# A change to a kernel

A Trainium2 kernel in raw Bass. Each change is traced through the code before it is run; then its result is given, and at the end why.

## The inputs

From the reference program:

~~~python
D_MODEL = 1024
BATCH = 1
SEQ = 512
DEPTH = 2
CTX_LEN = 256
GRID_W = 64
DEEPNORM_ALPHA = (2.0 * DEPTH) ** 0.25
DEEPNORM_BETA = (8.0 * DEPTH) ** -0.25
LN_EPS = 1e-6
SSD_HEAD_DIM = 64
D_SSD = D_MODEL
SSD_HEADS = D_SSD // SSD_HEAD_DIM
SSD_GROUPS = 4
SSD_HPG = SSD_HEADS // SSD_GROUPS
SSD_STATE = 128
SSD_CHUNK = 128
CONV_W = 5
CONV_CH = D_SSD + 2 * SSD_GROUPS * SSD_STATE
POOL_GROUPS = 4
POOL_CH = D_MODEL // 8
POOL_WINDOWS = (2, 4, 8, 16)
POOL_OUT = D_MODEL // POOL_GROUPS
PEER_HEADS = 8
N_KEYS = 128
N_EXPERTS = N_KEYS * N_KEYS
PEER_TOPK = 16
PEER_QDIM = 256
D_HALF = PEER_QDIM // 2
PEER_BLOCK = 128
COL_B = D_SSD
COL_C = COL_B + SSD_GROUPS * SSD_STATE
COL_DTF = COL_C + SSD_GROUPS * SSD_STATE
COL_DTB = COL_DTF + SSD_HEADS
SCAN_COLS = COL_DTB + SSD_HEADS
COL_Z = SCAN_COLS
COL_POOL = COL_Z + D_SSD
COL_GP = COL_POOL + POOL_GROUPS * POOL_CH
COL_GS = COL_GP + D_MODEL
W_IN_COLS = COL_GS + D_MODEL
~~~

The reference program's inputs, by name, type and shape:

~~~text
x: float32 [1, 512, 1024]
c: float32 [1, 1024]
ctx: float32 [1, 256, 1024]
c_ctx: float32 [1024]
w_mod: float32 [2, 1024, 6144]
b_mod: float32 [2, 6144]
w_in: float32 [2, 1024, 5664]
conv_w: float32 [2, 5, 2048]
conv_b: float32 [2, 2048]
a_log: float32 [2, 2, 16]
dt_bias: float32 [2, 2, 16]
d_skip: float32 [2, 16]
ssd_norm_g: float32 [2, 1024]
w_ssd_out: float32 [2, 1024, 1024]
pool_w: float32 [2, 4, 128, 256]
pool_scale: float32 [2, 1024]
w_o: float32 [2, 1024, 1024]
ln_g: float32 [2, 2, 1024]
ln_b: float32 [2, 2, 1024]
w_q: float32 [2, 1024, 2048]
sub_keys: float32 [2, 8, 2, 128, 128]
u_tab: float32 [2, 16384, 1024]
v_tab: float32 [2, 16384, 1024]
~~~

## The kernel

This version passes the check below. Parts that the changes do not touch are left out, as marked.

~~~python
from contextlib import ExitStack
import numpy as np
import concourse.bass as bass
from concourse import mybir
F32 = mybir.dt.float32
U32 = mybir.dt.uint32
F32R = mybir.dt.float32r
ALU = mybir.AluOpType
ACT = mybir.ActivationFunctionType
AX_X = mybir.AxisListType.X
LATENT, CONTEXT = 0, 1
P = 128
D = 1024
KT = D // P
DEPTH = 2
SEQ, CTX_LEN, GRID_W = 512, 256, 64
# ... lines 17 to 20 left out
GW = HPG * HEAD_DIM
CONV_W = 5
SCAN_TILES = 16
X_TILES, B_TILES = 8, 4
POOL_WINDOWS = (2, 4, 8, 16)
PEER_HEADS, N_KEYS, TOPK = 8, 128, 16
# ... lines 27 to 30 left out
WIDE = 256
PC_CONV, PC_BIAS, PC_SCALE, PC_NORM, PC_N = 0, 80, 96, 104, 112
HR_ALOG, HR_BIAS, HR_SKIP, HR_N = 0, 32, 64, 80
W_SCAN, W_Z, W_POOL, W_GP, W_GS, W_SSD, W_O, W_Q, W_MOD = 0, 8, 12, 14, 18, 22, 26, 30, 38
N_MOD = 6 * D // WIDE
N_WIDE = W_MOD + N_MOD
WIDE_SLOTS = 3
# ... lines 38 to 40 left out
RING = 8
NJ = 2
QUAD = P // NJ
RANKS = 16 // NJ
PAD = 8
NEG = -3.0e38
A_HT, A_XTOK, A_BT, A_CT, A_BTOK, A_ZS, A_HIN, A_SCR, A_ROWS = 0, 4096, 8192, 10240, 12288, 14336, 18432, 24576, 32000
A_TMP = A_HIN + 4096
A_NORM = A_SCR + 2048
# ... lines 50 to 55 stand in the diff
    def __init__(self, k, name):
        self.sem = k.ctx.enter_context(k.nc.semaphore(name))
        self.base = 0
    def at(self, n):
        return self.base + n
    def advance(self, n):
        self.base += n
def setup(nc, ctx, io):
    k = Bag()
    k.nc, k.ctx, k.io, k.wide_plan, k.wide_next = nc, ctx, io, [], 0
    k.used_up = 0
    k.free, k.place, k.sig, k.pre = SBUF_FREE, {}, {}, {}
# ... lines 68 to 73 left out
    k.res = sb("residual", [P, 6, D])
    k.wide = sb("wide_blocks", [P, WIDE_SLOTS, KT, WIDE])
# ... lines 76 to 80 left out
    k.ident = sb("identity", [P, P])
# ... lines 82 to 92 left out
    k.act_a = split("activation_a", A_HT)
    k.act_b = split("activation_b", A_XTOK)
# ... lines 95 to 97 left out
    k.ps = ctx.enter_context(nc.psum_tensor("banks", [P, 8, BANK], F32))
    k.loaded = Signal(k, "loaded")
    k.cols_loaded = Signal(k, "cols_loaded")
# ... lines 101 to 111 left out
    k.h_hi = Signal(k, "h_hi")
    k.h_ready = Signal(k, "h_ready")
# ... lines 114 to 128 left out
    k.consts_set = Signal(k, "consts_set")
# ... lines 130 to 151 left out
    k.pin_copied = Signal(k, "pin_copied")
    k.mixed_ready = Signal(k, "mixed_ready")
    k.gp_proj = Signal(k, "gp_proj")
# ... lines 155 to 157 left out
    k.gs_proj = Signal(k, "gs_proj")
    k.gs_sig = Signal(k, "gs_sig")
# ... lines 160 to 172 left out
        k.sig[name] = Signal(k, name)
    (k.top_ready, k.soft_done, k.picked, k.matched, k.chosen, k.spread, k.idx_ready, k.gate_copied, k.masks_ready,
     k.dots, k.lhs_ready, k.slot_free, k.acc_ready, k.acc_read, k.copy_proj, k.copy_ready) = k.sig.values()
    k.stored = Signal(k, "stored")
# ... lines 177 to 183 left out
    for name in ("turn", "h", "proj", "evac", "pad", "conv", "out"):
        k.pre[name] = Signal(k, "pre_" + name)
# ... lines 186 to 191 stand in the diff
    k.wide_landed = [Signal(k, f"wide_landed{i}") for i in range(WIDE_SLOTS)]
    k.landed = [Signal(k, f"row_landed{i}") for i in range(RING)]
    return k
def carve(k, *sizes):
    out, at = [], 0
# ... lines 197 to 203 left out
def load_wides(k, sp, upto):
    upto = min(upto, len(k.wide_plan))
    while k.wide_next < upto:
        n = k.wide_next
        layer, block = k.wide_plan[n]
        if n >= WIDE_SLOTS:
            sp.wait_ge(k.wide_used.sem, n - WIDE_SLOTS + 1)
        sp.dma_start(k.wide[:, n % WIDE_SLOTS].rearrange("p t c -> p (t c)"),
                     k.io["wide"][layer, block]).then_inc(k.wide_landed[n % WIDE_SLOTS].sem, 16)
        k.wide_next += 1
# ... lines 214 to 223 left out
def cut_wides(k, engine, last, unit=None):
    unit = unit or k.nc.gpsimd
    for n in range(k.next_cut, last + 1):
        for half, rows in enumerate(HALVES):
# ... lines 228 to 237 left out
def signal_used(k, matmul):
    if k.used_up:
        matmul.then_inc(k.wide_used.sem, k.used_up)
        k.used_up = 0
def finish_used(k, pe):
    if k.used_up:
        pe.drain().then_inc(k.wide_used.sem, k.used_up)
        k.used_up = 0
def product(k, pe, out, lhs, rhs, ready=None):
    nc = k.nc
    for kt in range(KT):
        if ready:
            ready(kt)
        if kt == KT // 2 and k.second_half:
            pe.wait_ge(k.wide_cut.sem, k.second_half)
            k.second_half = 0
        (lh, ll), (rh, rl) = lhs(kt), rhs(kt)
        signal_used(k, nc.tensor.matmul(out, lh, rh, start=(kt == 0), stop=False))
        nc.tensor.matmul(out, lh, rl, start=False, stop=False)
        last = nc.tensor.matmul(out, ll, rh, start=False, stop=(kt == KT - 1))
    return last
def turn_tokens(k, pe, NT, tb):
    for kt in range(KT):
        if kt >= 2:
            pe.wait_ge(k.h_hi.sem, k.h_hi.at(kt - 1))
        for t in range(NT):
# ... lines 264 to 284 stand in the diff
    cvec = cvec.rearrange("p (t s) -> p t s", s=2)
    n_blk = 2 * D // WIDE
    k.cut0 = k.next_round = k.next_cut = 0
    mods = more_mods(k, 0, 0, brow, parts, 0, 1, n_blk)
    with nc.Block() as block:
        @block.sync
        def _(sp):
            sp.dma_start(cvec, io["cvec"]).then_inc(k.cols_loaded.sem, 16)
# ... lines 293 to 296 left out
            for dst, src in ((k.ident[:], io["ident"]), (k.tri[:], io["tri"]), (k.iota[:], io["iota"]),
                             (k.fold[:], io["fold"])):
                sp.dma_start(dst, src).then_inc(k.loaded.sem, 16)
            for t in range(2):
                sp.dma_start(k.res[:, t], io["tokens"][t]).then_inc(k.loaded.sem, 16)
# ... lines 302 to 330 left out
def more_mods(k, layer, first, rows, parts, w0, rounds, per, alone=False):
    nc, io = k.nc, k.io
    ready0, used0, bias0, kept0 = k.mod_ready.base, k.mod_used.base, k.mod_bias.base, k.mod_kept.base
# ... lines 334 to 336 left out
    bank = (lambda i: 7) if alone else (lambda i: 6 + i % 2)
# ... lines 338 to 345 left out
        sp.dma_start(io["mods"][layer, :, cut], rows[0:2, 0:span]).then_inc(k.mod_kept.sem, 16)
# ... lines 347 to 402 left out
    v.hraw = r(k.arena[:, A_TMP:A_TMP + 2 * SEQ], 2)
# ... lines 404 to 415 left out
    nc, io = k.nc, k.io
    T = SEQ if stream == 0 else CTX_LEN
    NT, tb = T // P, (2 if stream == 0 else 0)
    v = mixer_views(k)
    upad = v.scr[:, 0:2 * 520].rearrange("p (a b) -> p a b", a=2)
    acc = v.scr[:, 1040:1040 + 1024].rearrange("p (a b) -> p a b", a=2)
    sx = v.scr[:, 2064:2064 + 1024].rearrange("p (a b) -> p a b", a=2)
    dt_parts = v.scr[:, 3088:3088 + T]
    mods = io["mods"][layer, stream]
    n_wide = 12 if full else 8
    last_cut = n_wide - 1
    hT = lambda kt, cut=slice(0, T): (k.act_a[:, kt, cut], k.act_d[:, kt, cut])
# ... lines 428 to 604 left out
        bias = v.hrow[:, HR_BIAS:HR_BIAS + 32].unsqueeze(1).to_broadcast([P, NT, 32])
# ... lines 606 to 649 left out
def stage_states(k, layer, stream, w0=None, rows=True, mod_layer=0, first=0, count=0):
    nc, io = k.nc, k.io
    T = SEQ if stream == 0 else CTX_LEN
    NT = T // P
# ... lines 654 to 658 left out
    kept0 = k.cum_kept.base
# ... lines 660 to 662 left out
    mods = more_mods(k, mod_layer, first, k.gates[:].rearrange("p a c -> p (a c)"), v.scr[:, 3 * D:3 * D + 512], w0, 1, count) if count else None
# ... lines 664 to 742 left out
    nc, io = k.nc, k.io
    T = SEQ if stream == 0 else CTX_LEN
    NT = T // P
# ... lines 746 to 764 left out
    mods = more_mods(k, mod_layer, first, gates[:, 4096 - count * WIDE:4096], k.arena[:, A_BTOK:A_BTOK + 512],
                     w0, 1, count, alone=True)
# ... lines 767 to 961 left out
def norm_root(k, act, stats, n):
    act.wait_ge(k.var_ready.sem, k.var_ready.at(n + 1))
    k.nc.scalar.activation(stats[:, 14:15], stats[:, 13:14], ACT.Sqrt, bias=k.eps[:]).then_inc(k.std_ready.sem, 1)
def output_order(NT):
# ... lines 966 to 972 stand in the diff
    grid = stream == 0
    ROWS, COLS = (SEQ // GRID_W, GRID_W) if grid else (1, CTX_LEN)
# ... lines 975 to 979 left out
    sig = s[:, 3072:3072 + 1024].rearrange("p (a b) -> p a b", a=2)
# ... lines 981 to 986 left out
    SW = COLS + 2 * PAD
# ... lines 988 to 992 left out
    sgs = k.arena[:, A_HIN:A_HIN + 4096].rearrange("p (m c) -> p m c", m=8)
    merged = k.arena[:, A_BT:A_BT + 4096].rearrange("p (m c) -> p m c", m=8)
# ... lines 995 to 1000 stand in the diff
    mods = io["mods"][layer, stream]
# ... lines 1002 to 1013 stand in the diff
                sp.dma_start(dst, src.unsqueeze(0).to_broadcast([P, D])).then_inc(k.loaded.sem, 16)
            load_wides(k, sp, w0 + n_wide + WIDE_SLOTS)
# ... lines 1016 to 1028 stand in the diff
                    k.used_up += 1
            pe.wait_ge(k.pin_copied.sem, k.pin_copied.at(4))
            for m in range(8):
# ... lines 1032 to 1038 stand in the diff
            for m in range(8):
# ... lines 1040 to 1046 stand in the diff
                    finish_used(k, pe)
                pe.wait_ge(k.mixed_ready.sem, k.mixed_ready.at(m // 2 + 1))
                nc.tensor.matmul(k.ps[:, 4 + m % 2, 0:T], pool_w[:, m // 2, (m % 2) * P:(m % 2 + 1) * P],
                                 mixed[:, m // 2, 0:T], start=True, stop=True).then_inc(k.yp_proj.sem, 1)
# ... lines 1051 to 1069 left out
            pe.wait_ge(k.gs_sig.sem, k.gs_sig.at(8))
# ... lines 1071 to 1082 left out
        def _(act):
            def squares(t):
                for g in range(GROUPS):
                    nc.scalar.activation(sig[:, 0, 0:GW], v.zs[:, t, g * GW:(g + 1) * GW], ACT.Square,
# ... lines 1087 to 1099 stand in the diff
                                 scale=1.0 / GW).then_inc(k.rms_ready.sem, 1)
            for m in range(8):
# ... lines 1102 to 1115 stand in the diff
                nc.scalar.activation(k.act_a[:, kt, 0:T], k.ps[:, 6 + kt % 2, 0:T], ACT.Copy,
                                     scale=v.pcols[:, PC_NORM + kt:PC_NORM + kt + 1]).then_inc(k.y_hi.sem, 1)
            for m in range(8):
# ... lines 1119 to 1121 left out
                nc.scalar.copy(k.act_c[:, m, 0:T], merged[:, m, 0:T]).then_inc(k.merged_hi.sem, 1)
# ... lines 1123 to 1128 left out
        @block.vector
        def _(dve):
# ... lines 1131 to 1140 stand in the diff
                dve.drain()
                nc.vector.tensor_copy(pa[:, :, PAD:PAD + COLS], grouped)
                dve.drain()
                src, dst, lo, hi, left, right = pa, pb, 1, SW, 1, 0
                w = 2
                while True:
# ... lines 1147 to 1150 left out
                    src, dst = dst, (pa if dst is pb else pb)
# ... lines 1152 to 1157 left out
                if grid:
                    nc.vector.tensor_copy(ra[:, PAD:PAD + ROWS], box)
                    dve.drain()
                    src, dst, lo, hi, left, right = ra, rb, 1, ROWS + 2 * PAD, 1, 0
# ... lines 1162 to 1218 left out
            for n, (q, t) in enumerate(output_order(NT)):
# ... lines 1220 to 1222 left out
                nc.vector.tensor_tensor(tmp[:, 0:WIDE], k.ps[:, n % 4, 0:WIDE], g1row[:, quarter], ALU.mult).then_inc(k.mix_read.sem, 1)
                dve.drain()
                x = k.res[:, tb + t, quarter]
# ... lines 1226 to 1231 stand in the diff
    for x in (k.pin_copied, k.mixed_ready, k.pin_proj):
        x.advance(4)
    for x in (k.gp_proj, k.gp_sig, k.yp_proj, k.merged0, k.gs_proj, k.gs_sig, k.ys_proj, k.merged1,
              k.yt_turned, k.yt_copied, k.y_hi, k.merged_hi, k.merged_lo, k.xt_ready, k.h_hi, k.h_ready):
# ... lines 1236 to 1244 left out
    e.mixed = v.scr[:, 2048:4096].rearrange("p (g c) -> p g c", g=4)
# ... lines 1246 to 1249 left out
def stage_reload(k, layer):
    nc, io = k.nc, k.io
    NT, ROWS, COLS = SEQ // P, SEQ // GRID_W, GRID_W
# ... lines 1253 to 1255 left out
    mixed, icnt, pool_w = early.mixed, early.icnt, early.pool_w
    SW = COLS + 2 * PAD
# ... lines 1258 to 1264 left out
    part = v.raw_hin[:, 5120:6144].rearrange("p (a c) -> p a c", a=2)
    sig = k.gates
# ... lines 1267 to 1276 left out
                sp.dma_start(sig[:, m], io["pre_gp"][m]).then_inc(k.reloaded[3].sem, 16)
# ... lines 1278 to 1282 left out
                                 io["pre_z"][2 * b + pair].rearrange("p (t c) -> p t c", t=2)).then_inc(k.reloaded[2].sem, 16)
# ... lines 1284 to 1360 left out
    nc, io = k.nc, k.io
    T, NT = CTX_LEN, CTX_LEN // P
# ... lines 1363 to 1442 left out
    nc, io = k.nc, k.io
    T, NT, tb = SEQ, SEQ // P, 2
# ... lines 1445 to 1454 left out
    sgs = k.arena[:, A_HIN:A_HIN + 4096].rearrange("p (m c) -> p m c", m=8)
# ... lines 1456 to 1458 left out
    cols = lambda w, m: (lambda kt: tuple(part[:, kt, (m % 2) * P:(m % 2 + 1) * P] for part in w))
    n_wide = 8
    mods = io["mods"][layer, LATENT]
    P0, G0 = k.reloaded[0].base, k.reloaded[1].base
# ... lines 1463 to 1468 left out
                sp.dma_start(sgs[:, m], io["pre_gs"][m]).then_inc(k.reloaded[1].sem, 16)
# ... lines 1470 to 1584 left out
def peer_views(k, NT):
    v = Bag()
    ring, h2T, scores, lhs, small, spare, pre = carve(k, RING * 2 * D, NT * D, NT * 2048, 8 * QUAD, 2536, D,
# ... lines 1588 to 1590 left out
    v.scores, v.g2, v.lng, v.lnb = scores, spare, k.rows[:, 0], k.rows[:, 1]
# ... lines 1592 to 1597 left out
        v.hT = pre[:, 0:4096].rearrange("p (t c) -> p t c", t=KT)
        v.upad = pre[:, 4096:5136].rearrange("p (a c) -> p a c", a=2)
        v.acc = pre[:, 5136:6160].rearrange("p (a c) -> p a c", a=2)
# ... lines 1601 to 1604 left out
    else:
        v.hT = k.rows[:].rearrange("p a (b c) -> p (a b) c", c=CTX_LEN)
        v.upad = spare[:, 0:2 * (CTX_LEN + 4)].rearrange("p (a c) -> p a c", a=2)
        v.acc = pre[:, 0:512].rearrange("p (a c) -> p a c", a=2)
        v.stage = pre[:, 512:576].rearrange("p (a c) -> p a c", a=1)
# ... lines 1610 to 1615 stand in the diff
    at = [0]
    b0 = {name: s.base for name, s in k.sig.items()}
# ... lines 1618 to 1646 left out
        for half in range(2):
# ... lines 1648 to 1670 left out
        nc.scalar.activation(raw, tv, ACT.Exp, bias=nmax, accum_out=esum).then_inc(k.soft_done.sem, 1)
# ... lines 1672 to 1718 left out
def weave(*threads):
    heads = [[next(g, None), n, g] for n, g in enumerate(threads)]
    while True:
        live = [h for h in heads if h[0] is not None]
        if not live:
            return
        first = min(live, key=lambda h: (h[0], h[1]))
        first[0] = next(first[2], None)
def stage_peer(k, layer, stream, w0, last_stage, ahead=False):
    nc, io = k.nc, k.io
    T = SEQ if stream == 0 else CTX_LEN
    NT, tb = T // P, (2 if stream == 0 else 0)
# ... lines 1731 to 1735 left out
    mods = io["mods"][layer, stream]
    UNITS = NT * PEER_HEADS
# ... lines 1738 to 1745 stand in the diff
    ld, r0 = k.loaded.base, k.landed[0].base
    start = {s: s.base for s in (k.xt_ready, k.h_ready, k.q_proj, k.q_copied, k.s_proj, k.s_copied)}
# ... lines 1748 to 1753 left out
    FIRST, REST, STEP = 6.0, 8.0, 2.0 * NT
# ... lines 1755 to 1758 left out
    ROW = 2.6
    dot_at = lambda g: FIRST + 22.0 + ROW * g
# ... lines 1761 to 1763 left out
    kept0 = [x.base for x in k.pre_kept]
    PRE_SCAN = X_TILES + B_TILES if short else SCAN_TILES
    Z_ITEMS, FIRST_Z = 8, 1 + PRE_SCAN
    ITEMS = FIRST_Z if short else FIRST_Z + Z_ITEMS + 20
    of_item = lambda e: (e - 1) // 2
    keep_of = lambda e: 2 + e % 2 if e == 0 or e >= FIRST_Z else (e - 1) % 2
    kept_before = lambda e: sum(1 for x in range(e) if keep_of(x) == keep_of(e))
# ... lines 1771 to 1776 stand in the diff
            sp.dma_start(v.keys, io["keys"][layer]).then_inc(k.loaded.sem, 16)
            if ahead:
                sp.dma_start(v.modh, io["mods"][ahead_layer, ahead_stream, 0:2 * D].rearrange("(a t p) -> p a t", a=2, p=P),
                             allow_slow_non_contiguous=True).then_inc(k.cols_loaded.sem, 16)
                sp.dma_start(v.pcols, io["pcols"][ahead_layer, :, 0:96]).then_inc(k.cols_loaded.sem, 16)
                sp.dma_start(v.wdt, io["w_dt"][ahead_layer]).then_inc(k.cols_loaded.sem, 16)
            load_wides(k, sp, w0 + PEER_HEADS + WIDE_SLOTS)
            def rows_in():
                for dst, src in ((v.g2, mods[5 * D:6 * D]), (v.lng, io["ln_g"][layer, 1]), (v.lnb, io["ln_b"][layer, 1])):
                    sp.dma_start(dst, src.unsqueeze(0).to_broadcast([P, D])).then_inc(k.loaded.sem, 16)
# ... lines 1787 to 1789 left out
            if ahead:
                for e in range(ITEMS):
# ... lines 1792 to 1794 left out
                    if e == 0:
                        dst, src = io["pre_dt"][:, 0:AN * 32], v.stage[:, 0, 0:AN * 32]
                    elif z < 0:
                        dst, src = io["pre_scan"][e - 1, :, 0:AT], v.acc[:, (e - 1) % 2]
                    else:
                        m = z - Z_ITEMS
                        dst = (io["pre_z"][z] if m < 0 else io["pre_pool"][m] if m < 4 else
                               io["pre_gp"][m - 4] if m < 12 else io["pre_gs"][m - 12])
                        src = v.stage[:, e % 2]
# ... lines 1804 to 1810 stand in the diff
                for i in range(RING):
                    sp.wait_ge(k.landed[i].sem, r0 + 16 * (SEL // RING))
                early = reload_views(k)
                for g in range(4):
                    sp.dma_start(early.mixed[:, g], io["pre_pool"][g]).then_inc(k.early_in.sem, 16)
                sp.dma_start(early.icnt, io["icnt_grid"].unsqueeze(0).to_broadcast([P, 4, SEQ])).then_inc(k.early_in.sem, 16)
                for dst, src in ((early.hrow, io["hrows"][0:1].to_broadcast([P, HR_N])),
                                 (early.dt, io["pre_dt"].rearrange("p (t c) -> p t c", c=32)),
                                 (early.pcols, io["pcols"][0]), (early.pool_w, io["pool_w"][0])):
                    sp.dma_start(dst, src).then_inc(k.early_in.sem, 16)
                sp.wait_ge(k.early_in.sem, 9 * 16)
            sp.wait_ge(k.loaded.sem, ld + 64)
            if last_stage:
                for t in range(NT):
                    sp.wait_ge(k.stored.sem, k.stored.at(t + 1))
                    sp.dma_start(io["out"][t * P:(t + 1) * P], k.res[:, tb + t]).then_inc(k.mods_stored.sem, 16)
# ... lines 1827 to 1850 left out
        def _(dve):
            def queries():
                yield 0.0
                rest = [k.res[:, tb + NT - late + i] for i in range(late)]
                for i in range(late):
                    norm_sums(k, dve, rest[i], v.late_stats[i])
                for i in range(late):
                    norm_rows(k, dve, rest[i], v.late_stats[i], first_g, first_b, i).then_inc(k.normed.sem, 1)
                for i, (m, lo, hi) in enumerate(passes):
                    yield score_at(i) + (0.2 if i < HEAD else 1.0 if NT == 2 else 4.0)
                    dve.wait_ge(k.s_proj.sem, nth(k.s_proj, i + 1))
                    dst = v.scores.rearrange("p (t c) -> p t c", t=NT)[:, lo:hi, m * P:(m + 1) * P]
                    nc.vector.tensor_copy(dst, k.ps[:, 5 + i % 2, lo * P:hi * P].rearrange("p (t c) -> p t c", c=P)) \
                        .then_inc(k.s_copied.sem, 1)
            def project():
                yield PRE
                dve.wait_ge(k.cols_loaded.sem, k.cols_loaded.at(48))
                nc.vector.tensor_scalar(v.modh[:, 1], v.modh[:, 1], 1.0, None, ALU.add).then_inc(k.consts_set.sem, 1)
                yield item_at(1) + 0.5
                dve.wait_ge(k.pre["evac"].sem, pre0["evac"] + 1)
                nc.vector.memset(v.upad, 0.0).then_inc(k.pre["pad"].sem, 1)
                for m in range(PRE_SCAN):
                    yield item_at(m + 2) + 1.5
                    dve.wait_ge(k.pre["evac"].sem, pre0["evac"] + m + 2)
                    if m >= 2:
                        dve.wait_ge(k.pre_kept[m % 2].sem, kept0[m % 2] + 16 * (m // 2))
                    a = v.acc[:, m % 2]
                    for j in range(CONV_W):
                        tap = v.pcols[:, PC_CONV + m * CONV_W + j:PC_CONV + m * CONV_W + j + 1]
                        u = v.upad[:, m % 2, j:j + AT]
                        if j == 0:
                            last = nc.vector.tensor_scalar(a, u, tap, None, ALU.mult)
                        else:
                            yield item_at(m + 2) + 1.5 + j
# ... lines 1885 to 1890 stand in the diff
                x = k.res[:, tb + t]
                a = 2 * (t % 2)
                wsum = v.scores[:, t * 2048:t * 2048 + D]
# ... lines 1894 to 1898 left out
                dve.drain().then_inc(k.stored.sem, 1)
            def retrieve():
# ... lines 1901 to 1914 left out
                for u in range(UNITS):
# ... lines 1916 to 1940 left out
                        if n == 12 and u + 2 < UNITS:
                            c.weigh(dve, u + 2)
# ... lines 1943 to 1949 stand in the diff
                yield 0.0
                for kt in range(KT):
                    act.wait_ge(k.xt_ready.sem, nth(k.xt_ready, kt // 4 + 1))
                    nc.scalar.activation(v.h2T[:, kt, 0:P], k.ps[:, 2 + kt // 4, kt % 4 * P:(kt % 4 + 1) * P], ACT.Identity,
                                         bias=k.nextmod[:, 0, kt:kt + 1], scale=k.nextmod[:, 1, kt:kt + 1]) \
                        .then_inc(k.h_ready.sem, 1)
                    if kt % 4 == 3 and kt // 4 < late:
                        norm_root(k, act, v.late_stats[kt // 4], kt // 4)
                def query(i):
                    m, lo, hi = passes[i]
                    act.wait_ge(k.q_proj.sem, nth(k.q_proj, i + 1))
                    if i >= 2:
                        act.wait_ge(k.s_proj.sem, nth(k.s_proj, i - 1))
                    cut = slice(lo * P, hi * P)
                    nc.scalar.copy(v.qT[:, i % 2, cut], k.ps[:, 2 + i % 2, cut]).then_inc(k.q_copied.sem, 1)
                for i in range(HEAD):
                    yield proj_at(i) + 0.4
                    query(i)
                for kt in range(KT):
                    yield REST + STEP / KT * (kt + 1) + 0.2
                    act.wait_ge(k.xt_ready.sem, nth(k.xt_ready, kt + 3))
                    nc.scalar.activation(v.h2T[:, kt, P:T], k.ps[:, kt % 2, 0:T - P], ACT.Identity,
                                         bias=k.nextmod[:, 0, kt:kt + 1], scale=k.nextmod[:, 1, kt:kt + 1]) \
                        .then_inc(k.h_ready.sem, 1)
                for i in range(HEAD, N):
                    yield proj_at(i) + lasts(i) + 0.5
                    query(i)
            def project():
# ... lines 1978 to 1992 left out
                for e in range(ITEMS):
# ... lines 1994 to 1997 left out
                    if z >= 0 and e >= FIRST_Z + 1:
                        act.wait_ge(k.pre_kept[keep_of(e)].sem, kept0[keep_of(e)] + 16 * kept_before(e))
                    if e == 0:
                        nc.scalar.copy(v.stage[:, 0, 0:AN * 32], bank[:, 0:AN * 32]).then_inc(k.pre["out"].sem, 1)
                        act.drain().then_inc(k.pre["evac"].sem, 1)
                    elif z < 0:
# ... lines 2004 to 2008 left out
                        nc.scalar.copy(v.upad[:, m % 2, 2:2 + AT], bank).then_inc(k.pre["evac"].sem, 1)
                        yield item_at(e + 1) + 8.0
                        smooth(m)
                    else:
# ... lines 2013 to 2018 stand in the diff
                        n = (t * NJ + j) * 2 + half
                        yield copy_at(n) + 2.0
                        act.wait_ge(k.copy_proj.sem, k.copy_proj.at(n + 1))
                        if t >= 1:
                            act.wait_ge(k.dots.sem, b0["dots"] + t * PEER_HEADS * RANKS)
                        nc.scalar.copy(k.copies[:, j, half * BANK:(half + 1) * BANK],
                                       k.ps[:, 4 + (n % 2 if t and two_banks else 0)]).then_inc(k.copy_ready.sem, 1)
            def retrieve():
                yield FIRST + 6.0
                c.softmax(act, 0)
                yield FIRST + 12.5
                c.take_gates(act, 0)
                yield from copies(0)
                yield FIRST + 13.0 + 8.0
                c.softmax(act, 1)
                for u in range(UNITS):
                    t = u // PEER_HEADS
                    for q in range(RANKS):
                        g = u * RANKS + q
                        yield dot_at(2 * g + 1) + 1.4
                        act.wait_ge(k.dots.sem, b0["dots"] + g + 1)
                        a = (g * NJ) % 32
                        nc.scalar.activation(c.gel[:, a:a + NJ], c.act_in[:, a:a + NJ], ACT.Gelu_apprx_tanh)
                        if q == 0:
                            act.wait_ge(k.masks_ready.sem, b0["masks_ready"] + u + 1)
                        if g >= 4:
                            act.wait_ge(k.slot_free.sem, b0["slot_free"] + g - 3)
                        act.drain()
                        for j in range(NJ):
                            last = nc.scalar.activation(v.lhs[:, g % 4, j], c.masked[:, q * NJ + j], ACT.Copy,
                                                        scale=c.gel[:, a + j:a + j + 1])
                        last.then_inc(k.lhs_ready.sem, 1)
                        if q == 2 and u + 1 < UNITS:
                            c.take_gates(act, u + 1)
                        if q == 5 and u + 2 < UNITS:
                            c.softmax(act, u + 2)
                    if u % PEER_HEADS == PEER_HEADS - 1 and t + 1 < NT:
                        yield from copies(t + 1)
# ... lines 2057 to 2063 stand in the diff
                def score(i):
                    m, lo, hi = passes[i]
# ... lines 2066 to 2131 left out
            def project():
# ... lines 2133 to 2155 left out
                for e in range(1, ITEMS):
# ... lines 2157 to 2164 left out
                    for half in range(2):
                        for kt in range(KT) if 0 <= z < Z_ITEMS else range(half * 4, half * 4 + 4):
# ... lines 2167 to 2173 left out
                            else:
                                last = nc.tensor.matmul(k.ps[:, 5 + e % 2, 0:AT], w[:, kt, (e - 1) % 2 * P:((e - 1) % 2 + 1) * P],
                                                        v.hT[:, kt], start=(kt == 0), stop=(kt == KT - 1))
                            signal_used(k, last)
                    last.then_inc(k.pre["proj"].sem, 1)
# ... lines 2179 to 2184 stand in the diff
                if t == 1 and ahead and short:
                    pe.wait_ge(k.pre["evac"].sem, pre0["evac"] + ITEMS)
                for j in range(NJ):
                    for half in range(2):
# ... lines 2189 to 2201 left out
            def retrieve():
                yield FIRST + 11.0
                c.spread(pe, 0)
                yield from copies(0)
                for u in range(UNITS):
                    t = u // PEER_HEADS
                    a = 2 * (t % 2)
                    first, final = u % PEER_HEADS == 0, u % PEER_HEADS == PEER_HEADS - 1
                    if first and t == 1:
                        pe.wait_ge(k.q_copied.sem, nth(k.q_copied, N))
                    if first and t >= 2:
                        pe.wait_ge(k.acc_read.sem, k.acc_read.at(t - 1))
                    for q in range(RANKS):
                        g = u * RANKS + q
                        yield dot_at(2 * g + 1) + 2.4
                        pe.wait_ge(k.lhs_ready.sem, b0["lhs_ready"] + g + 1)
                        for half in range(2):
                            for j in range(NJ):
                                mm = nc.tensor.matmul(
                                    k.ps[j * QUAD:(j + 1) * QUAD, a + half], v.lhs[:, g % 4, j],
                                    v.ring[:, (g * NJ + j) % RING, D + half * BANK:D + (half + 1) * BANK],
                                    start=(first and q == 0), stop=(final and q == RANKS - 1), skip_group_check=True)
                        mm.then_inc(k.slot_free.sem, 1)
                        if q == 0 and u + 1 < UNITS:
                            c.spread(pe, u + 1)
                    if final:
# ... lines 2228 to 2240 stand in the diff
                            ("out", ITEMS)):
            k.pre[name].advance(count)
    k.xt_ready.advance(KT + 2)
    k.h_ready.advance(2 * KT)
# ... lines 2245 to 2262 left out
def build(nc, io):
    with ExitStack() as ctx:
        k = setup(nc, ctx, io)
        plan = k.wide_plan
        blocks = lambda layer, *spans: [(layer, b) for a, z in spans for b in range(a, z)]
        queries = (W_Q, W_MOD)
        mixer = ((W_SCAN, W_POOL), (W_POOL, W_GP), (W_GS, W_SSD), (W_GP, W_GS), (W_SSD, W_Q))
# ... lines 2270 to 2276 stand in the diff
        w = stage_outputs(k, CONTEXT, False, w, 0, 20, 4)
        w = stage_merge(k, 0, CONTEXT, w)
        w = stage_peer(k, 0, CONTEXT, w, False, ahead=True)
# ... lines 2280 to 2283 left out
        w = stage_peer(k, 0, LATENT, w, False, ahead=True)
        stage_return(k, 1)
        stage_states(k, 1, CONTEXT, rows=False)
# ... lines 2287 to 2293 stand in the diff
    return w.reshape(KT, P, n, WIDE).transpose(2, 1, 0, 3).reshape(n, P, KT * WIDE)
def inverse_counts(length, win):
# ... lines 2296 to 2298 left out
def kernel(x, c, ctx, c_ctx, w_mod, b_mod, w_in, conv_w, conv_b, a_log, dt_bias, d_skip,
# ... lines 2300 to 2302 left out
    A = np.asarray
    w_in = A(w_in)
    wide = np.empty((DEPTH, N_WIDE, P, KT * WIDE), np.float32)
# ... lines 2306 to 2312 left out
    cols = lambda a: A(a).reshape(DEPTH, -1, P).transpose(0, 2, 1)
# ... lines 2314 to 2337 left out
    io = {}
    for name, a in arrays.items():
        arrays[name] = np.ascontiguousarray(a)
        io[name] = nc.dram_tensor(f"in_{name}", a.shape, F32, kind="ExternalInput").ap()
    io["mods"] = nc.dram_tensor("mod_rows", (DEPTH, 2, 6 * D), F32, kind="Internal").ap()
    for name, tiles in (("pre_scan", SCAN_TILES), ("pre_z", 8), ("pre_pool", 4), ("pre_gp", 8), ("pre_gs", 8), ("pre_part", 8)):
        io[name] = nc.dram_tensor(name, (tiles, P, SEQ), F32, kind="Internal").ap()
    io["cum"] = nc.dram_tensor("cum_rows", (4, 32, P), F32, kind="Internal").ap()
    io["pre_dt"] = nc.dram_tensor("pre_dt", (P, P), F32, kind="Internal").ap()
# ... lines 2347 to 2350 left out
~~~

## The check

Each version is built for the chip and then run in the instruction-level simulator with its race detector on. The run must end, and the outputs must be finite and agree with the reference within bounds. A version can fail by a data race, a semaphore race, a deadlock, NaN or inf, wrong values, a read of memory that it has not written, or a refusal by the build. The simulator fills memory that was never written with NaN and refuses most reads of bytes that still belong to an earlier tile.

## Change 1, to the kernel above

~~~diff
--- before.py
+++ after.py
@@ -50,6 +50,8 @@
 ARENA = A_ROWS + PC_N + HR_N + KT * 32 + 16 + 4 * 288 + 480 - 200
 PRE_WORDS = {2: 7200 + 96, 4: 512 + 64 + 16 + 96 + 256}
 PRE_BLOCKS = {2: 22, 4: 6}
+HALF_BLOCKS, HALF_Z = 10, 0
+HALF = SEQ // 2
 class Bag:
     pass
 class Signal:
@@ -186,6 +188,11 @@
     k.pre_kept = [Signal(k, f"pre_kept{i}") for i in range(4)]
     k.reloaded = [Signal(k, f"reloaded{i}") for i in range(4)]
     k.early_in = Signal(k, "early_in")
+    k.half_turned = Signal(k, "half_turned")
+    k.half_h = Signal(k, "half_h")
+    k.half_proj = Signal(k, "half_proj")
+    k.half_out = Signal(k, "half_out")
+    k.half_kept = [Signal(k, f"half_kept{i}") for i in range(2)]
     k.pooled = Signal(k, "pooled")
     k.part_ready = Signal(k, "part_ready")
     k.part_kept = [Signal(k, f"part_kept{i}") for i in range(2)]
@@ -264,21 +271,21 @@
             last = k.nc.tensor.transpose(k.ps[:, kt % 2, t * P:(t + 1) * P],
                                          k.res[:, tb + t, kt * P:(kt + 1) * P], k.ident[:])
         last.then_inc(k.xt_ready.sem, 1)
-def modulate(k, act, v, T):
+def modulate(k, act, v, T, at=0):
     for kt in range(KT):
         act.wait_ge(k.xt_ready.sem, k.xt_ready.at(kt + 1))
         if kt >= 2:
             act.wait_ge(k.h_ready.sem, k.h_ready.at(kt - 1))
-        for dst, sig in ((k.act_a[:, kt, 0:T], None), (v.hraw[:, kt % 2, 0:T], k.h_hi)):
+        for dst, sig in ((k.act_a[:, kt, at:at + T], None), (v.hraw[:, kt % 2, at:at + T], k.h_hi)):
             op = k.nc.scalar.activation(dst, k.ps[:, kt % 2, 0:T], ACT.Identity,
                                         bias=v.modc[:, 0, kt:kt + 1], scale=v.modc[:, 1, kt:kt + 1])
             if sig:
                 op.then_inc(sig.sem, 1)
-def modulate_rest(k, dve, v, low, T):
+def modulate_rest(k, dve, v, low, T, at=0):
     for kt in range(KT):
         dve.wait_ge(k.h_hi.sem, k.h_hi.at(kt + 1))
-        k.nc.vector.tensor_tensor(low[:, kt, 0:T], v.hraw[:, kt % 2, 0:T], k.act_a[:, kt, 0:T].bitcast(F32),
-                                  ALU.subtract).then_inc(k.h_ready.sem, 1)
+        k.nc.vector.tensor_tensor(low[:, kt, at:at + T], v.hraw[:, kt % 2, at:at + T],
+                                  k.act_a[:, kt, at:at + T].bitcast(F32), ALU.subtract).then_inc(k.h_ready.sem, 1)
 def stage_mods(k):
     nc, io = k.nc, k.io
     cvec, brow, parts = carve(k, KT * 2, 2 * D, 2 * WIDE)
@@ -966,7 +973,7 @@
     early = [(q, t) for q in range(2) for t in range(NT)]
     late = [(2, 0), (2, 1), (3, 0)] + [x for t in range(2, NT) for x in ((2, t), (3, t - 1))] + [(3, NT - 1)]
     return early + late
-def stage_merge(k, layer, stream, w0):
+def stage_merge(k, layer, stream, w0, kept=0):
     nc, io = k.nc, k.io
     T = SEQ if stream == 0 else CTX_LEN
     NT, tb = T // P, (2 if stream == 0 else 0)
@@ -995,6 +1002,10 @@
     mixed = k.arena[:, A_TMP:A_TMP + 2048].rearrange("p (g c) -> p g c", g=4)
     hT = lambda kt, cut=slice(0, T): (k.act_a[:, kt, cut], k.act_b[:, kt, cut])
     yT = hT
+    fresh = slice(kept, T)
+    hF = lambda kt: hT(kt, fresh)
+    gp_kept = s[:, 5120:7168].rearrange("p (m c) -> p m c", m=8)
+    P0, S0, G0 = (k.reloaded[i].base for i in range(3))
     mT = lambda kt, cut: (k.act_c[:, kt, cut], k.act_e[:, kt, cut])
     cols = lambda w, m: (lambda kt: tuple(part[:, kt, (m % 2) * P:(m % 2 + 1) * P] for part in w))
     n_wide = 18
@@ -1002,12 +1013,20 @@
     with nc.Block() as block:
         @block.sync
         def _(sp):
+            if kept:
+                for g in range(4):
+                    sp.dma_start(mixed[:, g, 0:kept], io["pre_pool"][g, :, 0:kept]).then_inc(k.reloaded[0].sem, 16)
             sp.dma_start(pool_w, io["pool_w"][layer]).then_inc(k.loaded.sem, 16)
             ic = (io["icnt_grid"] if grid else io["icnt_line"])
             sp.dma_start(icnt, ic.unsqueeze(0).to_broadcast([P, 4, T])).then_inc(k.loaded.sem, 16)
             sp.dma_start(g1row, mods[2 * D:3 * D].unsqueeze(0).to_broadcast([P, D])).then_inc(k.loaded.sem, 16)
             sp.dma_start(k.nextmod[:], mods[3 * D:5 * D].rearrange("(a t p) -> p a t", a=2, p=P),
                          allow_slow_non_contiguous=True).then_inc(k.cols_loaded.sem, 16)
+            if kept:
+                for m in range(8):
+                    sp.dma_start(sgs[:, m, 0:kept], io["pre_gs"][m, :, 0:kept]).then_inc(k.reloaded[1].sem, 16)
+                for m in range(8):
+                    sp.dma_start(gp_kept[:, m], io["pre_gp"][m, :, 0:kept]).then_inc(k.reloaded[2].sem, 16)
             load_wides(k, sp, w0 + 10 + WIDE_SLOTS)
             sp.wait_ge(k.merged0.sem, k.merged0.at(8))
             for dst, src in ((lng, io["ln_g"][layer, 0]), (lnb, io["ln_b"][layer, 0])):
@@ -1016,13 +1035,13 @@
             sp.wait_ge(k.loaded.sem, ld + 80)
         @block.tensor
         def _(pe):
-            turn_tokens(k, pe, NT, tb)
+            turn_tokens(k, pe, NT - kept // P, tb + kept // P)
             pe.wait_ge(k.h_hi.sem, k.h_hi.at(KT))
             for g in range(4):
                 w = take_wide(k, pe, w0 + g // 2)
                 if g >= 2:
                     pe.wait_ge(k.pin_copied.sem, k.pin_copied.at(g - 1))
-                product(k, pe, k.ps[:, g % 2, 0:T], cols(w, g), hT,
+                product(k, pe, k.ps[:, g % 2, fresh], cols(w, g), hF,
                         ready=(lambda kt: pe.wait_ge(k.h_ready.sem, k.h_ready.at(kt + 1))) if g == 0 else None) \
                     .then_inc(k.pin_proj.sem, 1)
                 if g % 2 == 1:
@@ -1032,7 +1051,7 @@
                 w = take_wide(k, pe, w0 + 2 + m // 2)
                 if m >= 2:
                     pe.wait_ge(k.gs_sig.sem, k.gs_sig.at(m - 1))
-                product(k, pe, k.ps[:, m % 2, 0:T], cols(w, m), hT).then_inc(k.gs_proj.sem, 1)
+                product(k, pe, k.ps[:, m % 2, fresh], cols(w, m), hF).then_inc(k.gs_proj.sem, 1)
                 if m % 2 == 1:
                     k.used_up += 1
             pe.wait_ge(k.loaded.sem, ld + 48)
@@ -1040,7 +1059,7 @@
                 w = take_wide(k, pe, w0 + 6 + m // 2)
                 if m >= 2:
                     pe.wait_ge(k.merged0.sem, k.merged0.at(m - 1))
-                product(k, pe, k.ps[:, 2 + m % 2, 0:T], cols(w, m), hT).then_inc(k.gp_proj.sem, 1)
+                product(k, pe, k.ps[:, 2 + m % 2, fresh], cols(w, m), hF).then_inc(k.gp_proj.sem, 1)
                 if m % 2 == 1:
                     k.used_up += 1
                 if m == 7:
@@ -1087,13 +1106,13 @@
                                          accum_out=v.e32[:, t, g:g + 1])
                     act.drain()
             round_wides(k, act, w0)
-            modulate(k, act, v, T)
+            modulate(k, act, v, T - kept, kept)
             round_wides(k, act, w0 + 1)
             for g in range(4):
                 if g == 2:
                     round_wides(k, act, w0 + 2)
                 act.wait_ge(k.pin_proj.sem, k.pin_proj.at(g + 1))
-                nc.scalar.copy(mixed[:, g, 0:T], k.ps[:, g % 2, 0:T]).then_inc(k.pin_copied.sem, 1)
+                nc.scalar.copy(mixed[:, g, fresh], k.ps[:, g % 2, fresh]).then_inc(k.pin_copied.sem, 1)
                 if g < NT:
                     squares(g)
             nc.scalar.activation(rms[:, 0:NT], v.e32[:, 0:NT, 0:GROUPS], ACT.Sqrt, bias=k.eps[:],
@@ -1102,14 +1121,21 @@
                 if m % 2 == 0:
                     round_wides(k, act, w0 + 2 + m // 2 + 1)
                 act.wait_ge(k.gs_proj.sem, k.gs_proj.at(m + 1))
-                nc.scalar.activation(sgs[:, m, 0:T], k.ps[:, m % 2, 0:T], ACT.Sigmoid).then_inc(k.gs_sig.sem, 1)
+                nc.scalar.activation(sgs[:, m, fresh], k.ps[:, m % 2, fresh], ACT.Sigmoid).then_inc(k.gs_sig.sem, 1)
+                if kept and m == 3:
+                    act.wait_ge(k.reloaded[1].sem, S0 + 128)
+                    nc.scalar.activation(sgs[:, :, 0:kept], sgs[:, :, 0:kept], ACT.Sigmoid)
             for m in range(8):
                 if m % 2 == 0:
                     round_wides(k, act, w0 + 6 + m // 2 + 1)
                 act.wait_ge(k.gp_proj.sem, k.gp_proj.at(m + 1))
                 if m >= 2:
                     act.wait_ge(k.merged0.sem, k.merged0.at(m - 1))
-                nc.scalar.activation(sig[:, m % 2, 0:T], k.ps[:, 2 + m % 2, 0:T], ACT.Sigmoid) \
+                if kept:
+                    if m == 0:
+                        act.wait_ge(k.reloaded[2].sem, G0 + 128)
+                    nc.scalar.activation(sig[:, m % 2, 0:kept], gp_kept[:, m], ACT.Sigmoid)
+                nc.scalar.activation(sig[:, m % 2, fresh], k.ps[:, 2 + m % 2, fresh], ACT.Sigmoid) \
                     .then_inc(k.gp_sig.sem, 1)
             for kt in range(KT):
                 act.wait_ge(k.yt_turned.sem, k.yt_turned.at(kt + 1))
@@ -1131,10 +1157,12 @@
             nc.vector.memset(pa, 0.0)
             nc.vector.memset(ra, 0.0)
             nc.vector.memset(rb, 0.0)
-            modulate_rest(k, dve, v, k.act_b, T)
+            modulate_rest(k, dve, v, k.act_b, T - kept, kept)
             dve.wait_ge(k.cols_loaded.sem, k.cols_loaded.at(16))
             nc.vector.tensor_scalar(k.nextmod[:, 1], k.nextmod[:, 1], 1.0, None, ALU.add)
             dve.wait_ge(k.loaded.sem, ld + 48)
+            if kept:
+                dve.wait_ge(k.reloaded[0].sem, P0 + 64)
             for g, win in enumerate(POOL_WINDOWS):
                 dve.wait_ge(k.pin_copied.sem, k.pin_copied.at(g + 1))
                 grouped = mixed[:, g, 0:T].rearrange("p (r c) -> p r c", r=ROWS)
@@ -1226,6 +1254,9 @@
                 nc.vector.scalar_tensor_tensor(x, x, ALPHA, tmp[:, 0:WIDE], ALU.mult, ALU.add)
                 if q == 3 and t < n_now:
                     layer_norm(k, dve, k.res[:, tb + t], stats, lng, lnb, t)
+    if kept:
+        for x, n in zip(k.reloaded, (4, 8, 8)):
+            x.advance(16 * n)
     k.loaded.advance(80)
     k.cols_loaded.advance(16)
     k.rms_ready.advance(1)
@@ -1610,6 +1641,8 @@
         v.modh = pre[:, 576:592].rearrange("p (a t) -> p a t", a=2)
         v.pcols = pre[:, 592:688]
         v.wdt = pre[:, 688:944].rearrange("p (t c) -> p t c", c=32)
+        v.half_mod = pre[:, 688:704].rearrange("p (a t) -> p a t", a=2)
+        v.half_hT = scores[:, 0:KT * HALF].rearrange("p (t c) -> p t c", c=HALF)
     return v
 def chooser(k, layer, v):
     nc = k.nc
@@ -1738,8 +1771,9 @@
     SEL = UNITS * TOPK
     GROUPS_N = SEL // NJ
     M = 2 * PEER_HEADS
-    N_BLOCKS = PEER_HEADS + (PRE_BLOCKS[NT] if ahead else 0)
     short = NT == 4
+    half = ahead and short
+    N_BLOCKS = PEER_HEADS + (PRE_BLOCKS[NT] if ahead else 0) + (HALF_BLOCKS if half else 0)
     ahead_layer, ahead_stream = (1, CONTEXT) if short else (0, LATENT)
     AT, ab = (CTX_LEN, 0) if short else (SEQ, 2)
     AN = AT // P
@@ -1771,6 +1805,9 @@
     copy_at = lambda n: FIRST + 13.0 + 3.0 * n if n < 2 * NJ else dot_at(n // (2 * NJ) * PEER_HEADS * TOPK - 1) + 5.0
     two_banks = short or not ahead
     freed_at = lambda q: dot_at(2 * q + 1) + 4.0
+    HALF_W, HALF_ITEMS = w0 + PEER_HEADS + PRE_BLOCKS[NT], 2 * HALF_BLOCKS
+    HALF_AT, HALF_STEP = dot_at(2 * PEER_HEADS * TOPK + 2 * TOPK) + 4.0, 520.0 / HALF_ITEMS
+    half_at = lambda e: HALF_AT + 20.0 + HALF_STEP * e
     with nc.Block() as block:
         @block.sync
         def _(sp):
@@ -1804,7 +1841,21 @@
                     sp.dma_start(dst, src).then_inc(k.pre_kept[keep_of(e)].sem, 16)
                 if short:
                     rows_in()
+                if half:
+                    sp.dma_start(v.half_mod, io["mods"][layer + 1, LATENT, 0:2 * D].rearrange("(a t p) -> p a t", a=2, p=P),
+                                 allow_slow_non_contiguous=True).then_inc(k.cols_loaded.sem, 16)
+                    for e in range(HALF_ITEMS):
+                        load_wides(k, sp, HALF_W + e // 2 + WIDE_SLOTS)
+                        sp.wait_ge(k.half_out.sem, k.half_out.at(e + 1))
+                        m = e - HALF_Z
+                        dst = (io["pre_z"][e // 2, :, e % 2 * WIDE:(e % 2 + 1) * WIDE] if m < 0 else
+                               io["pre_pool"][m, :, 0:HALF] if m < 4 else
+                               io["pre_gs"][m - 4, :, 0:HALF] if m < 12 else io["pre_gp"][m - 12, :, 0:HALF])
+                        sp.dma_start(dst, v.acc[:, e % 2]).then_inc(k.half_kept[e % 2].sem, 16)
                 load_wides(k, sp, w0 + N_BLOCKS + WIDE_SLOTS)
+                if half:
+                    for i in range(2):
+                        sp.wait_ge(k.half_kept[i].sem, k.half_kept[i].at(8 * HALF_ITEMS))
                 for i in range(4):
                     sp.wait_ge(k.pre_kept[i].sem, kept0[i] + 16 * sum(1 for e in range(ITEMS) if keep_of(e) == i))
             if ahead and not short:
@@ -1885,6 +1936,10 @@
                             dve.drain()
                             last = nc.vector.scalar_tensor_tensor(a, u, tap, a, ALU.mult, ALU.add)
                     last.then_inc(k.pre["conv"].sem, 1)
+            def halves():
+                yield HALF_AT - 20.0
+                dve.wait_ge(k.cols_loaded.sem, k.cols_loaded.at(64))
+                nc.vector.tensor_scalar(v.half_mod[:, 1], v.half_mod[:, 1], 1.0, None, ALU.add).then_inc(k.consts_set.sem, 1)
             def finish(t):
                 dve.wait_ge(k.loaded.sem, ld + 64)
                 dve.wait_ge(k.acc_ready.sem, k.acc_ready.at(t + 1))
@@ -1943,7 +1998,7 @@
                     if u % PEER_HEADS == 1 and t >= 1:
                         finish(t - 1)
                 finish(NT - 1)
-            weave(queries(), retrieve(), *([project()] if ahead else []))
+            weave(queries(), retrieve(), *([project()] if ahead else []), *([halves()] if half else []))
         @block.scalar
         def _(act):
             def queries():
@@ -2013,6 +2068,23 @@
                         kind = ACT.Silu if z < Z_ITEMS else ACT.Copy if z < Z_ITEMS + 4 else ACT.Sigmoid
                         nc.scalar.activation(v.stage[:, e % 2], bank, kind).then_inc(k.pre["out"].sem, 1)
                         act.drain().then_inc(k.pre["evac"].sem, 1)
+            def halves():
+                yield HALF_AT + 1.0
+                act.wait_ge(k.consts_set.sem, k.consts_set.at(2))
+                for kt in range(KT):
+                    yield HALF_AT + 1.5 * (kt + 1)
+                    act.wait_ge(k.half_turned.sem, k.half_turned.at(kt + 1))
+                    nc.scalar.activation(v.half_hT[:, kt], k.ps[:, 6, kt % 2 * HALF:(kt % 2 + 1) * HALF], ACT.Identity,
+                                         bias=v.half_mod[:, 0, kt:kt + 1], scale=v.half_mod[:, 1, kt:kt + 1]) \
+                        .then_inc(k.half_h.sem, 1)
+                for i in range(2):
+                    act.wait_ge(k.pre_kept[i].sem, kept0[i] + 16 * sum(1 for e in range(ITEMS) if keep_of(e) == i))
+                for e in range(HALF_ITEMS):
+                    yield half_at(e) + 6.5
+                    act.wait_ge(k.half_proj.sem, k.half_proj.at(e + 1))
+                    if e >= 2:
+                        act.wait_ge(k.half_kept[e % 2].sem, k.half_kept[e % 2].at(16 * (e // 2)))
+                    nc.scalar.copy(v.acc[:, e % 2], k.ps[:, 6, e % 2 * HALF:(e % 2 + 1) * HALF]).then_inc(k.half_out.sem, 1)
             def copies(t):
                 for j in range(NJ):
                     for half in range(2):
@@ -2057,7 +2129,7 @@
                     if u % PEER_HEADS == 1 and t >= 1:
                         norm_root(k, act, c.stats, late + t - 1)
                 norm_root(k, act, c.stats, late + NT - 1)
-            weave(queries(), retrieve(), *([project()] if ahead else []))
+            weave(queries(), retrieve(), *([project()] if ahead else []), *([halves()] if half else []))
         @block.tensor
         def _(pe):
             def queries():
@@ -2179,6 +2251,40 @@
                     if e % 2 == 0:
                         k.used_up += 1
                 finish_used(k, pe)
+            def halves():
+                yield HALF_AT
+                pe.wait_ge(k.stored.sem, k.stored.at(2))
+                for kt in range(KT):
+                    yield HALF_AT + 1.5 * kt
+                    if kt >= 2:
+                        pe.wait_ge(k.half_h.sem, k.half_h.at(kt - 1))
+                    for t in range(HALF // P):
+                        last = nc.tensor.transpose(k.ps[:, 6, kt % 2 * HALF + t * P:kt % 2 * HALF + (t + 1) * P],
+                                                   k.res[:, tb + t, kt * P:(kt + 1) * P], k.ident[:])
+                    last.then_inc(k.half_turned.sem, 1)
+                for e in range(HALF_ITEMS):
+                    yield half_at(e)
+                    n = HALF_W + e // 2
+                    w = k.wide[:, n % WIDE_SLOTS]
+                    if e == 0:
+                        pe.wait_ge(k.half_h.sem, k.half_h.at(KT))
+                    if e % 2 == 0:
+                        pe.wait_ge(k.wide_landed[n % WIDE_SLOTS].sem, 16 * (n // WIDE_SLOTS + 1))
+                    if e >= 2:
+                        pe.wait_ge(k.half_out.sem, k.half_out.at(e - 1))
+                    for kt in range(KT):
+                        if kt and kt % 2 == 0:
+                            yield half_at(e) + kt
+                        out, part = k.ps[:, 6, e % 2 * HALF:(e % 2 + 1) * HALF], slice(e % 2 * P, (e % 2 + 1) * P)
+                        if e < HALF_Z:
+                            last = nc.tensor.matmul(out, v.half_hT[:, kt, part], w[:, kt], start=(kt == 0), stop=(kt == KT - 1))
+                        else:
+                            last = nc.tensor.matmul(out, w[:, kt, part], v.half_hT[:, kt], start=(kt == 0), stop=(kt == KT - 1))
+                        signal_used(k, last)
+                    last.then_inc(k.half_proj.sem, 1)
+                    if e % 2 == 1:
+                        k.used_up += 1
+                finish_used(k, pe)
             def copies(t):
                 if t == 1:
                     pe.wait_ge(k.s_copied.sem, nth(k.s_copied, N))
@@ -2228,13 +2334,17 @@
                         pe.drain().then_inc(k.acc_ready.sem, 1)
                         if t + 1 < NT:
                             yield from copies(t + 1)
-            weave(queries(), retrieve(), *([project()] if ahead else []))
+            weave(queries(), retrieve(), *([project()] if ahead else []), *([halves()] if half else []))
     k.loaded.advance(64)
     if ahead:
         k.dt_parts.advance(1)
         k.dt_moved.advance(1)
-        k.cols_loaded.advance(48)
-        k.consts_set.advance(1)
+        k.cols_loaded.advance(64 if half else 48)
+        k.consts_set.advance(2 if half else 1)
+        if half:
+            for x, n in ((k.half_turned, KT), (k.half_h, KT), (k.half_proj, HALF_ITEMS), (k.half_out, HALF_ITEMS),
+                         (k.half_kept[0], 8 * HALF_ITEMS), (k.half_kept[1], 8 * HALF_ITEMS)):
+                x.advance(n)
         for i in range(4):
             k.pre_kept[i].advance(16 * sum(1 for e in range(ITEMS) if keep_of(e) == i))
         for name, count in (("turn", KT), ("h", KT), ("proj", ITEMS), ("evac", ITEMS), ("pad", 1), ("conv", PRE_SCAN),
@@ -2270,7 +2380,7 @@
         early, late = (W_MOD, W_MOD + 8), (W_MOD + 8, N_WIDE)
         plan += blocks(0, early, *mixer[:1], late, *mixer[1:], queries, (W_SCAN, W_SSD))
         plan += blocks(1, early, (W_MOD + 8, W_MOD + 16)) + blocks(0, (W_SSD, W_Q), queries)
-        plan += blocks(1, (W_SCAN, W_SCAN + PRE_BLOCKS[4]), *mixer[:1], (W_MOD + 16, N_WIDE), *mixer[1:], queries)
+        plan += blocks(1, (W_SCAN, W_SCAN + PRE_BLOCKS[4]), *mixer[1:4], *mixer[:1], (W_MOD + 16, N_WIDE), *mixer[1:], queries)
         w = stage_mods(k)
         w = stage_project(k, 0, CONTEXT, w, True)
         w = stage_states(k, 0, CONTEXT, w, mod_layer=0, first=8, count=12)
@@ -2287,7 +2397,7 @@
         w = stage_project(k, 1, LATENT, w, True)
         stage_states(k, 1, LATENT)
         w = stage_outputs(k, LATENT, False, w, 1, 16, 8)
-        w = stage_merge(k, 1, LATENT, w)
+        w = stage_merge(k, 1, LATENT, w, HALF)
         stage_peer(k, 1, LATENT, w, True)
 def wide_blocks(w):
     n = w.shape[1] // WIDE
~~~

### Trace

1. The diff, hunk by hunk.
- Constants: `HALF_BLOCKS, HALF_Z = 10, 0`, `HALF` = 256.
- New semaphores: `half_turned`, `half_h`, `half_proj`, `half_out`, two `half_kept`.
- `modulate` and `modulate_rest` gain a column offset `at`.
- `stage_merge` gains `kept`: DMAs into `mixed`, `sgs` and `gp_kept`, and products restricted to `fresh` (256:512) in banks 0 to 3.
- `peer_views`: `half_mod` over `pre[688:704]`, `half_hT` over `scores[0:2048]`.
- `stage_peer`: time constants, SP stores and loads, DVE, ACT and PE `halves()` threads on bank 6, and advances.
- `build`: the plan gains `mixer[1:4]`, and the last merge receives `HALF`.

2. `modulate` with at=256, T=256. PE now turns tokens 4 and 5 of `res` (tb+2, two tiles) into columns 0:256 of bank `kt % 2`. ACT reads `k.ps[:, kt % 2, 0:T]` and writes columns 256:512 of `act_a` and `hraw`. Does the early DMA into `mixed[:, g, 0:256]` meet `hraw`? Both start at A_TMP. `hraw` rows occupy A_TMP+256..512 and +768..1024. `mixed` targets occupy 0..256, 512..768, 1024..1280 and 1536..1792. They are disjoint.

3. Does the fresh copy into `mixed[:, g, 256:512]` destroy `hraw` too early? The g=0 product waits `h_ready.at(kt + 1)` for each kt, so all `hraw` reads by DVE end before `pin_proj` rises, and the copy waits on `pin_proj`. Closed. DVE pooling waits `P0 + 64`, which is 4 DMAs of 16, and `pin_copied`.

4. `sgs`: 8 DMAs give 128, awaited as `S0 + 128`. The in-place sigmoid after m=3 has no increment, but it precedes the m=4..7 activations on ACT's strict FIFO, and VectorE waits `gs_sig.at(8)` before it multiplies with `sgs`. For `gp_kept`, `G0 + 128` is awaited at m=0, and the kept half of `sig` is written before the fresh half that increments `gp_sig`. Advances of 4, 8 and 8 times 16 match. The neighbours of `s[:, 5120:7168]` are in left-out lines; nothing can be settled about an overlay there.

5. Plan order: `mixer[1:4]` is pool (2 blocks), gs (4) and gp (4), 10 in all. The stores give m<4 to `pre_pool`, m<12 to `pre_gs`, the rest to `pre_gp`. Item e uses block `e // 2`, half `e % 2`. The order agrees, and raw values are stored because the merge applies Sigmoid.

6. Wide slots. At e=0 SP loads up to HALF_W+2, needing `wide_used` ≥ HALF_W, which is everything before. At e=2 block HALF_W+3 needs HALF_W+1; `used_up` rises after e=1 and is signalled on the first matmul of e=2, whose block HALF_W+1 is already resident. At the end `finish_used` supplies the tenth. No cycle appears.

7. `half_mod` over `wdt`: SP issues this DMA after the ITEMS loop, whose stores follow each item's output, so item 0's `wdt` reads are past. `cols_loaded.at(64)` is 48 + 16, `consts_set.at(2)` follows the DVE add, and the advances are 64 and 2. `half_hT` overlies scores of t=0; PE waits `stored.at(2)` first, which follows `finish(1)`. That also makes both residual tiles final.

8. `v.acc`: ACT waits `pre_kept[0..1]` before e=0, then `half_kept[e % 2].at(16 * (e // 2))`. For e=2 that is 16, for e=19 it is 144. The final 160 is `8 * HALF_ITEMS`. Sound.

9. Queue order for a cycle. `HALF_AT` = 28 + 2.6·288 + 4 = 780.8; `half_at(e)` = 800.8 + 26e. `finish(1)` falls near 774 to 777, earlier. The only copies in the period are t=3, at 28 + 2.6·383 + 5 = 1028.8, with ACT at 1030.8. A half item could cross them only with its last PE piece between 1028.8 and 1030.3; those pieces fall at 1014.8 (e=8) and 1040.8 (e=9). PE waits `half_h.at(kt - 1)` at 780.8 + 1.5kt, and ACT signals that at an earlier slot. No deadlock follows.

10. PSUM: who else uses bank 6? Scores and project items use `5 + … % 2`; `copies(1)` waits `s_copied` and `evac + ITEMS` before the half period. Later copies use 4 and 5, accumulators 0 to 3. No printed use of bank 6 remains.

11. Within `halves`, however, both slots are in one bank: `k.ps[:, 6, kt % 2 * HALF:(kt % 2 + 1) * HALF]`, 256 fp32 each, 2 KiB together. Can PE write one half while ACT reads the other?
- kt=0: two transposes write columns 0:256 and raise `half_turned` to 1. ACT's activation, waiting for 1, reads columns 0:256.
- kt=1: PE has no wait, since `if kt >= 2` guards it, and writes columns 256:512 of bank 6.
- kt=2: PE waits `half_h.at(1)`, so only kt=0's read is closed; ACT may be reading kt=1's columns 256:512 while PE writes 0:256.
The byte ranges differ, but the bank and all four quadrants are the same. The Trainium skill's PSUM page states that a TensorE write and a ScalarE read of one bank and quadrant collide even at disjoint columns, and that nothing arbitrates.

12. Does a later line order the item loop? e=0 raises `half_proj` to 1, and ACT copies columns 0:256. For e=1, `if e >= 2` skips the wait, so `half_out` does not hold its eight matmuls, which write 256:512, behind that copy. For e=2 PE waits `half_out.at(1)`, meaning copy 0 only. At e=19 PE's `half_out` wait covers copies only through 17. The yields set only queue positions per engine, not completion across engines.

13. Accumulation bits: `start` at e=1 clears the bank's bits, but group 0 is already stopped. Values in a collision-free order would be right. Operands are legal: PE reads SBUF, ACT reads PSUM and writes SBUF, and each output stays in one bank.

14. Weighing. The bookkeeping, weight order, overlays and queue times close as far as the lines show. The standing fault is bank 6: PE's write of one half and ACT's read of the other are unordered in the transposes, from the first pair on. The unseen layout around `gp_kept` is a smaller risk. The forecast is a PSUM bank conflict, first at kt=1 of the transposes; the remaining doubt is whether the detector charges disjoint columns of one bank.

Verdict before the run: it fails with a data race (chance of passing: 36 in 100).

### Result

The version failed with a data race.

~~~text
PsumBankConflict: PSUM bank conflict (core 0): PE WRITE(banks) and the earlier Activation READ(banks) both use PSUM bank 6, partitions 0-31, and nothing orders them: the earlier instruction is Activation instruction #1684 and engine PE is only synchronized with Activation instructions through #1683.
Prior Instruction I-18773 : ACT Activation wait:S[half_turned]>=1 out=[dt.float32@arena_65_set+20480:[[33896, 128], [1, 256]]] in=[dt.float32@banks_set+3072:[[4096, 128], [1, 256]], dt.float32@arena_65_set+33432:[[33896, 128], [1, 1]], dt.float32@arena_65_set+33440:[[33896, 128], [1, 1]], 0] func=ActivationFunctionType.Identity  update:S[half_h]++1
Current Instruction I-21051 :  PE Matmult out=[dt.float32@banks_set+3328:[[4096, 128], [1, 128]]] in=[dt.float32@identity_56_set:[[128, 128], [1, 128]], dt.float32@residual_49_set+2176:[[6144, 128], [1, 128]]] start_tensor_calc=True stop_tensor_calc=True is_transpose=True tile_size=(128, 128) tile_position=(0, 0) 
~~~

## Trying a fix

Step 11 found this: the message's PE write at `banks` +3328 is the kt=1 transpose, and Activation instruction #1684 reads +3072, the kt=0 half of bank 6. A repair must make each transpose pair wait for the immediately preceding ACT read; the try makes each item wait likewise.

~~~diff
--- before.py
+++ after.py
@@ -2257,6 +2257,6 @@
                 for kt in range(KT):
                     yield HALF_AT + 1.5 * kt
-                    if kt >= 2:
-                        pe.wait_ge(k.half_h.sem, k.half_h.at(kt - 1))
+                    if kt >= 1:
+                        pe.wait_ge(k.half_h.sem, k.half_h.at(kt))
                     for t in range(HALF // P):
                         last = nc.tensor.transpose(k.ps[:, 6, kt % 2 * HALF + t * P:kt % 2 * HALF + (t + 1) * P],
@@ -2271,6 +2271,6 @@
                     if e % 2 == 0:
                         pe.wait_ge(k.wide_landed[n % WIDE_SLOTS].sem, 16 * (n // WIDE_SLOTS + 1))
-                    if e >= 2:
-                        pe.wait_ge(k.half_out.sem, k.half_out.at(e - 1))
+                    if e >= 1:
+                        pe.wait_ge(k.half_out.sem, k.half_out.at(e))
                     for kt in range(KT):
                         if kt and kt % 2 == 0:
~~~

Each PE write into bank 6 now follows all earlier ACT reads there, and ACT already waits for PE. Counts stay unchanged. ACT copy e-1 sits 19.5 before PE item e in queue time; each transpose's awaited activation has an equal time, whose predecessors need only earlier PE work, so no cycle is expected. The main risk is a hidden second fault, likely at the left-out layout around `gp_kept`. Chance of passing: 70 in 100.

The patched version passed the check.

The patched version passes, so the reported conflict is gone and the new waits cause no deadlock in the simulator; it was not run on a chip. The patch cures the fault. Waiting for the preceding ACT read is not the only possible repair, as the try's word "must" suggests: putting the two halves in different banks would also keep the two engines apart, if the left-out lines leave a second bank free. The patch gives up the overlap of PE's write into one half of bank 6 with ACT's read of the other, which the rule forbids. No run tested the item-loop hunk alone, and the pass confirms nothing particular about the left-out layout around `gp_kept`.

## Why change 1 failed

The deciding rule comes from the Trainium skill's PSUM page: a TensorE write and a ScalarE read may not meet in one bank and 32-partition quadrant, even at disjoint columns. Before the change these lines did not exist, and no printed stage used bank 6 in this period. A chip could be harmed wherever the two accesses overlap in time: that page measures this pairing as `PSUM_COLLISION`, with colliding readers mostly getting wrong data.

The trace in hindsight. The forecast was right, and step 11 decided it: the message names the pair that the step left open at kt=1. Step 14's doubt is settled, since the checker does charge disjoint columns of one bank.

Step 12's site, the item loop, was not reported on its own, and the patched version adds the wait `half_out.at(e)` there. The queue times of step 9 left room for the stricter waits: the patched version ran to its end. Step 4 rested on left-out lines for the neighbours of `gp_kept`; the pass shows only that the simulator found no fault there.

To carry over. When a change lets two of TensorE, ScalarE and VectorE access one PSUM bank and 32-partition quadrant, check that each access is ordered after the other engine's earlier accesses there, reads against reads included, because disjoint columns do not keep the two engines apart.
